# A change to a kernel

A Trainium2 kernel in raw Bass for eight cores. Each change is traced through the code before it is run; then its result is given, and at the end why.

## The inputs

From the reference program:

~~~python
D_MODEL = 2048
BATCH = 8
SEQ = 2048
DEPTH = 1
CHUNK = 64
SUB_CHUNK = 16
N_SUB = CHUNK // SUB_CHUNK
A_HEADS = 8
A_HEAD_DIM = 128
A_WIDTH = A_HEADS * A_HEAD_DIM
B_HEADS = 4
B_KEY_DIM = 128
B_VAL_DIM = 256
B_KEY_WIDTH = B_HEADS * B_KEY_DIM
B_VAL_WIDTH = B_HEADS * B_VAL_DIM
GK_RANK = 16
GATE_LOGIT_NORMALIZER = 16.0
IN_WIDTH = 4 * A_WIDTH + 2 * B_KEY_WIDTH + 2 * B_VAL_WIDTH + GK_RANK + 2 * D_MODEL
FFN_HIDDEN = -(-(8 * D_MODEL) // (3 * 256)) * 256
N_MOD = 6
EPS = 1e-6
kernel_name = "hgrn2_gla_parallel_hybrid_adaln"
def setup_inputs(seed: int = 0) -> dict:
    key = jax.random.key(seed)
    ks = jax.random.split(key, 20)
    D, L = D_MODEL, DEPTH
    def nrm(k, shape, s):
        return jax.random.normal(k, shape, jnp.float32) * s
    return {
        "x": nrm(ks[0], (BATCH, SEQ, D), 1.0),
        "c": nrm(ks[1], (BATCH, D), 1.0),
        "w_ada": nrm(ks[2], (L, D, N_MOD * D), 0.5 * D ** -0.5),
        "b_ada": nrm(ks[3], (L, N_MOD * D), 0.01),
        "norm1_w": 1.0 + nrm(ks[4], (L, D), 0.02),
        "w_in": nrm(ks[5], (L, D, IN_WIDTH), D ** -0.5),
        "w_gk2": nrm(ks[6], (L, GK_RANK, B_KEY_WIDTH), GK_RANK ** -0.5),
        "b_gk2": nrm(ks[7], (L, B_KEY_WIDTH), 0.01),
        "lb_param": nrm(ks[8], (L + 1, A_WIDTH), 0.5),
        "a_norm_w": 1.0 + nrm(ks[9], (L, A_HEAD_DIM), 0.02),
        "b_norm_w": 1.0 + nrm(ks[10], (L, B_VAL_DIM), 0.02),
        "w_up_a": nrm(ks[11], (L, A_WIDTH, D), A_WIDTH ** -0.5),
        "w_up_b": nrm(ks[12], (L, B_VAL_WIDTH, D), B_VAL_WIDTH ** -0.5),
        "w_o": nrm(ks[13], (L, D, D), D ** -0.5),
        "norm2_w": 1.0 + nrm(ks[14], (L, D), 0.02),
        "w_ffn_in": nrm(ks[15], (L, D, 2 * FFN_HIDDEN), D ** -0.5),
        "w_ffn_out": nrm(ks[16], (L, FFN_HIDDEN, D), FFN_HIDDEN ** -0.5),
        "final_norm_w": 1.0 + nrm(ks[17], (D,), 0.02),
    }
~~~

## The kernel

This version passes the check below. Parts that the changes do not touch are left out, as marked.

~~~python
import numpy as np
import concourse.bass as bass
import concourse.mybir as mybir
from concourse.bass_utils import run_bass_kernel_spmd
from contextlib import ExitStack
F32 = mybir.dt.float32
BF16 = mybir.dt.bfloat16
AF = mybir.ActivationFunctionType
ALU = mybir.AluOpType
D = 2048
T = 2048
ST = 1024
NST = T // ST
EPS = 1e-6
UNIT = 512
KB = 1024
NSLOT = 6
GK = 4
MPLAIN = 2
SM_BADA = 0
SM_N1 = 96
SM_N2 = 112
SM_NF = 128
SM_LB0 = 144
SM_LB1 = 152
SM_ANW = 160
SM_BNW = 161
SM_BGK = 163
SM_C = 167
SM_LO = 183
NSM = 184
TABLE = {AF.Tanh: 'S', AF.Silu: 'S', AF.Ln: 'L', AF.Exp: 'L'}
class Tl:
    def __init__(self, base, name, off, ncols, dtype, parts=128, p0=0, keys=None, gran=0):
        self.base, self.name, self.off, self.ncols, self.dtype = base, name, off, ncols, dtype
        self.parts, self.p0, self.fixed, self.gran = parts, p0, keys, gran
        self.esz = 2 if dtype == BF16 else 4
        size = ncols * self.esz
        if name == 'PS':
            ap = base[p0:p0 + parts, :]
            if dtype == BF16:
                ap = ap.bitcast(BF16)
            self.ap = ap[:, off // self.esz:off // self.esz + ncols]
            self.keys = keys
            return
        ap = base[p0:p0 + parts, off // 4:(off + size + 3) // 4]
        if dtype == BF16:
            ap = ap.bitcast(BF16)
        self.ap = ap
        unit = gran or UNIT
        self.keys = keys or tuple((name, unit, u) for u in range(off // unit, (off + size - 1) // unit + 1))
    def cols(self, lo, hi, p0=None, parts=None):
        return Tl(self.base, self.name, self.off + lo * self.esz, hi - lo, self.dtype,
                  self.parts if parts is None else parts, self.p0 if p0 is None else p0, self.fixed, self.gran)
class Key:
    def __init__(self, ap, keys):
        self.ap, self.keys = ap, keys
# ... lines 58 to 60 left out
LAT = {'pe': 0.21, 'act': 0.12, 'dve': 0.10, 'pool': 0.15}
class Graph:
    def __init__(self, nc, es):
        self.nc, self.es = nc, es
        self.eng = {'pe': nc.tensor, 'act': nc.scalar, 'dve': nc.vector, 'pool': nc.gpsimd, 'sp': nc.sync}
        self.ops = []
        self.lastw = {}
        self.readers = {}
        self.K = 0.0
        self.nsem = 0
    def newsem(self, name):
        self.nsem += 1
        return self.es.enter_context(self.nc.semaphore(f"{name}_{self.nsem}"))
    def op(self, eng, fns, reads=(), writes=(), cost=0.2, key=0.0, dsem=None, nbytes=0, table=None, after=(), lag=0.0):
        o = Op()
        o.lag = lag
        o.idx = len(self.ops)
        o.eng, o.cost, o.dsem, o.nbytes, o.table = eng, cost, dsem, nbytes, table
        o.fns = fns if isinstance(fns, (list, tuple)) else [fns]
        o.key = self.K + key + 1e-6 * o.idx
        preds = {}
        for t in reads:
            for k in t.keys:
                w = self.lastw.get(k)
                if w is not None:
                    preds[w] = 2
                if k[0] == 'PS':
                    for r in self.readers.get(k, ()):
                        if self.ops[r].eng != eng:
                            preds.setdefault(r, 1)
        for t in writes:
            for k in t.keys:
                w = self.lastw.get(k)
                if w is not None:
                    preds.setdefault(w, 1)
                for r in self.readers.get(k, ()):
                    preds.setdefault(r, 1)
        for a in after:
            preds.setdefault(a.idx, 1)
        preds.pop(o.idx, None)
        for t in reads:
            for k in t.keys:
                self.readers.setdefault(k, []).append(o.idx)
        for t in writes:
            for k in t.keys:
                self.lastw[k] = o.idx
                self.readers[k] = []
        o.preds = preds
        self.ops.append(o)
        return o
# ... lines 111 to 216 left out
def build_nc(trace=None):
    nc = bass.Bass("TRN2", target_bir_lowering=False)
    def din(name, shape):
        return nc.dram_tensor(name, list(shape), F32, kind="ExternalInput").ap()
# ... lines 221 to 227 left out
    w_ada_d = din("w_ada_l", [64, 128, 2048])
    w_in_d = din("w_in_l", [56, 128, 2048])
# ... lines 230 to 237 left out
    outT = nc.dram_tensor("outT", [16, 128, T], F32, kind="ExternalOutput").ap()
    with ExitStack() as es:
        g = Graph(nc, es)
        SBb = es.enter_context(nc.sbuf_tensor("SB", [128, 207 * KB // 4], F32))
        PSb = [es.enter_context(nc.psum_tensor(f"PS{i}", [128, 512], F32)) for i in range(8)]
        def sb(off, n, dt, parts=128):
            return Tl(SBb, 'SB', off, n, dt, parts)
        def bank(i, dt=F32):
            return Tl(PSb[i], 'PS', 0, 512 if dt == F32 else 1024, dt, keys=(('PS', i),))
        o = 0
        def const(n, dt, gran=0):
            nonlocal o
            t = Tl(SBb, 'SB', o, n, dt, gran=gran)
            if gran:
                t = Tl(SBb, 'SB', o, n, dt, keys=None, gran=gran)
            o += (n * t.esz + 63) // 64 * 64
            return t
# ... lines 255 to 279 left out
        WOF = 16 * KB
        HT = 44 * KB
        MG = 76 * KB
        Y = 108 * KB
        Z = 140 * KB
        def ring(off, n, cols, dt):
            esz = 2 if dt == BF16 else 4
            tiles = [sb(off + i * cols * esz, cols, dt) for i in range(n)]
            st = [0]
            def nxt():
                st[0] += 1
                return tiles[(st[0] - 1) % n]
            return nxt
        hT = [sb(HT + 2 * KB * k, 1024, BF16) for k in range(16)]
# ... lines 294 to 321 left out
        def dbank():
            dpos[0] += 1
            return dring[(dpos[0] - 1) % len(dring)]
        def sbank():
            spos[0] += 1
            return 4 + (spos[0] - 1) % 4
        wsem = [g.newsem("w") for _ in range(NSLOT)]
        wpos = [0]
        def isap(x):
            return isinstance(x, Tl)
        def act(out, in_, func, bias=None, scale=None, key=0.0):
            kw = {}
            if bias is not None:
                kw['bias'] = bias.ap if isap(bias) else bias
            if scale is not None:
                kw['scale'] = scale.ap if isap(scale) else scale
            aps = [x for x in (bias, scale) if isap(x)]
            n = in_.ncols
            cost = 0.19 + n * 0.000833 + 0.09 * len(aps)
            return g.op('act', lambda e: e.activation(out=out.ap, in_=in_.ap, func=func, **kw), reads=[in_] + aps,
                 writes=[out], cost=cost, key=key, table=TABLE.get(func))
        def tt(out, in0, in1, op, key=0.0, in1ap=None, outap=None, in0ap=None):
            return g.op('dve', lambda e: e.tensor_tensor(out=outap if outap is not None else out.ap,
                                                  in0=in0ap if in0ap is not None else in0.ap,
                                                  in1=in1ap if in1ap is not None else in1.ap, op=op),
                 reads=[in0, in1], writes=[out], cost=0.155 + in0.ncols * 0.00104, key=key)
        def padd(out, in0, in1, key=0.0):
            g.op('pool', lambda e: e.tensor_tensor(out=out.ap, in0=in0.ap, in1=in1.ap, op=ALU.add),
                 reads=[in0, in1], writes=[out], cost=0.3 + in0.ncols * 0.0027, key=key)
        def ts(out, in0, s1, s2, op0, op1, key=0.0):
            aps = [x for x in (s1, s2) if isap(x)]
            v1 = s1.ap if isap(s1) else s1
            v2 = s2.ap if isap(s2) else s2
            g.op('dve', lambda e: e.tensor_scalar(out=out.ap, in0=in0.ap, scalar1=v1, scalar2=v2, op0=op0, op1=op1),
                 reads=[in0] + aps, writes=[out], cost=0.16 + in0.ncols * 0.00052 + 0.05 * len(aps), key=key)
        def stt(out, in0, s, in1, op0, op1, key=0.0, accum=None):
            aps = [s] if isap(s) else []
            v = s.ap if isap(s) else s
            kw = {'accum_out': accum.ap} if accum is not None else {}
            return g.op('dve', lambda e: e.scalar_tensor_tensor(out=out.ap, in0=in0.ap, scalar=v, in1=in1.ap, op0=op0, op1=op1, **kw),
                 reads=[in0, in1] + aps, writes=[out] + ([accum] if accum is not None else []),
                 cost=0.2 + in0.ncols * 0.00104 + (0.1 if accum is not None else 0), key=key)
        def copy(out, in_, key=0.0, eng='dve', outap=None, inap=None, n=None):
            n = in_.ncols if n is None else n
            if eng == 'dve':
                f = 0.00052 if in_.name == 'SB' else 0.00104
                g.op('dve', lambda e: e.tensor_copy(out=outap if outap is not None else out.ap,
                                                    in_=inap if inap is not None else in_.ap),
                     reads=[in_], writes=[out], cost=0.155 + n * f, key=key)
            else:
                act(out, in_, AF.Copy, key=key)
        def dma(q, out, in_, sem, reads=(), writes=(), nbytes=0, key=0.0, after=(), lag=0.0):
            oa = out.ap if hasattr(out, 'keys') else out
            ia = in_.ap if hasattr(in_, 'keys') else in_
            return g.op(q, lambda e: e.dma_start(out=oa, in_=ia), reads=list(reads), writes=list(writes), dsem=sem,
                        nbytes=nbytes, cost=0.6, key=key, after=after, lag=lag)
        def memset(t, v):
            g.op('dve', lambda e: e.memset(t.ap, v), writes=[t], cost=0.1 + t.ncols * 0.001)
        def mm(fns, reads, writes, cost, key=0.0):
            g.op('pe', fns, reads=reads, writes=writes, cost=cost, key=key)
        hold = []
        def wload(src, ncols, key=0.0, after=(), lag=0.0):
            i = wpos[0] % NSLOT
            wpos[0] += 1
            t = sb(WOF + i * 4096, ncols, BF16)
            full = sb(WOF + i * 4096, 2048, BF16)
            dma('pool', t, src, wsem[i], writes=[full], nbytes=128 * ncols * 4, key=key - 20.0, after=list(after) + hold, lag=lag)
            return t
        def wpair(t, src, sem, key=0.0):
            dma('pool', t, src, sem, writes=[t], nbytes=512 * t.ncols, key=key - 20.0)
            return t
        def wload2(src, key=0.0, ncols=4096):
            wpos[0] += wpos[0] % 2
            i = wpos[0] % NSLOT
            wpos[0] += 2
            return wpair(sb(WOF + i * 4096, ncols, BF16), src, wsem[i], key)
        def H(t, hf):
            if isinstance(hf, tuple):
                return t.cols(hf[0], hf[0] + hf[1])
            return t.cols(hf * 512, hf * 512 + 512)
        def width(hf):
            return hf[1] if isinstance(hf, tuple) else 512
        def dense_half(w, acts, hf, evac, gk=GK):
            nk = len(acts)
            n = width(hf)
            p = bank(dbank()).cols(0, n)
            for k0 in range(0, nk, gk):
                ks = range(k0, min(nk, k0 + gk))
                fns = [(lambda e, k=k: e.matmul(p.ap, w.ap[:, k * 128:(k + 1) * 128], H(acts[k], hf).ap,
                                                start=(k == 0), stop=(k == nk - 1))) for k in ks]
                mm(fns, [w] + [H(acts[k], hf) for k in ks], [p], 0.000421 * n * len(ks))
                g.K += 0.000421 * n * len(ks)
            evac(hf, p)
        def product(p, w, acts, first, again=False):
            nk = len(acts)
            for k0 in range(0, nk, GK):
                ks = range(k0, min(nk, k0 + GK))
                fns = [(lambda e, k=k: e.matmul(p.ap, w.ap[:, k * 128:(k + 1) * 128], acts[k].ap,
                                                start=(first and k == 0), stop=(k == nk - 1),
                                                skip_group_check=again)) for k in ks]
                mm(fns, [w] + [acts[k] for k in ks], [p], 0.2154 * len(ks))
                g.K += 0.2154 * len(ks)
        def vtt(out, in0, in1, op, reads, writes, n, key=0.0):
            g.op('dve', lambda e: e.tensor_tensor(out=out, in0=in0, in1=in1, op=op), reads=reads, writes=writes,
                 cost=0.16 + n * 0.00052, key=key)
# ... lines 427 to 463 left out
        def rr(t, c):
            return t.ap.rearrange("p (n t) -> p n t", t=c)
# ... lines 466 to 480 left out
            def again():
                for i in range(hk):
                    mid = ev[i].cols(512, 1536)
                    s_ = sums[i].ap.rearrange("p (n c) -> p n c", n=1).broadcast_to([128, 2, 512])
                    vtt(rr(both[i], 512), rr(mid, 512), s_, ALU.add, [mid, sums[i]], [both[i]], 1024, key=-8.0)
            return bs, make, again
        def tt16(out, in0, in1, op, n):
            vtt(out.ap, in0.ap, in1.ap, op, [in0, in1], [out], n, key=-10.0)
        def dense(src, acts, evac, gk=GK, w=None):
            w = w or wload(src, len(acts) * 128)
            for hf in range(2):
                dense_half(w, acts, hf, evac, gk)
# ... lines 493 to 497 left out
        usem = [g.newsem("u") for _ in range(4)]
# ... lines 499 to 513 left out
        for t_ in persA + persB:
            memset(t_, 0.0)
        for t_, c_ in ((cm64, 64), (cm128, 128)):
            memset(t_, 1.0)
            g.op('dve', lambda e, t_=t_, c_=c_: e.memset(t_.ap.rearrange("p (n c) -> p n c", c=c_)[:, :, 0:1], 0.0),
                 writes=[t_], cost=0.1)
        def sm(c0, n=1):
            return smalls.cols(c0, c0 + n)
        tt(lbt, sm(SM_LB0, 8), sm(SM_LB1, 8), ALU.subtract)
        act(lbt, lbt, AF.Tanh, scale=0.5)
        ts(alpha, lbt, 0.25, 0.75, ALU.mult, ALU.add)
# ... lines 525 to 527 left out
        ts(bsc1, sm(SM_BADA + 16, 16), 1.0, None, ALU.add, ALU.bypass)
        def col(t, i):
            return t.cols(i, i + 1)
        def ada_chunk(m, w, key):
            stt(w, w, 1.0, cond, ALU.mult, ALU.mult, accum=col(modr, m), key=key)
        def norm_finish(acc, rs, hf):
            accs = acc if isinstance(acc, list) else [acc]
            p = bank(sbank()).cols(0, width(hf))
            mm([lambda e, n=n, a=a: e.matmul(p.ap, onesD.ap, H(a, hf).ap, start=(n == 0), stop=(n == len(accs) - 1))
                for n, a in enumerate(accs)], [onesD] + [H(a, hf) for a in accs], [p], 0.0018 * width(hf) * len(accs))
            act(H(rs, hf), p, AF.Ln, bias=EPS)
            act(H(rs, hf), H(rs, hf), AF.Exp, scale=-0.5)
        def phaseA_first():
            adar = ring(172 * KB, 8, 2048, BF16)
            asem = [g.newsem("a") for _ in range(8)]
            xall = [sb(Y + 4 * KB * k, 1024, F32) for k in range(16)]
            rs = sb(MG, 1024, F32)
            r_q = ring(MG + 4 * KB, 4, 1024, F32)
            nb = [bank(0), bank(1)]
            xl = [dma('sp', xall[k], xT[k, :, 0:ST], xsem[k], writes=[xall[k]], nbytes=1 << 19, key=-500) for k in range(16)]
            for k in range(16):
                q = r_q()
                act(q, xall[k], AF.Square, key=-300)
                for hf in range(2):
                    mm([lambda e, k=k, hf=hf, q=q: e.matmul(nb[hf].ap, onesD.ap, H(q, hf).ap, start=(k == 0), stop=(k == 15))],
                       [onesD, H(q, hf)], [nb[hf]], 0.87, key=-300)
            for hf in range(2):
                act(H(rs, hf), nb[hf], AF.Ln, bias=EPS, key=-300)
                act(H(rs, hf), H(rs, hf), AF.Exp, scale=-0.5, key=-300)
            ccol = sb(MG + 20 * KB, 16, BF16)
            act(ccol, sm(SM_C, 16), AF.Silu, key=-800)
            ws = []
            banks = [[bank(2 * j + hf) for hf in range(2)] for j in range(3)]
            hts = []
            gate = {1: 8, 2: 11}
            for kc in range(16):
                for i in range(2):
                    m = 16 * (1 - i) + kc
                    n = 2 * kc + i
                    w = adar()
                    dma('pool', w, w_adc_d[m], asem[n % 8], writes=[w], nbytes=1 << 20, key=-400 + n,
                        after=[xl[gate.get(n, 13)]] if 0 < n < 8 else ())
                    if n % 2 and n < 6:
                        ws.append(wload(w_in_d[(8, 0, 24)[n // 2]], 2048, key=-380 + n + 0.5, after=[xl[13]]))
                    p = bank(6 + i)
                    mm([lambda e, p=p, w=w, k=k: e.matmul(p.ap[:, 0:1], w.ap[:, k * 128:(k + 1) * 128], ccol.ap[:, k:k + 1],
                                                          start=(k == 0), stop=(k == 15)) for k in range(16)],
                       [w, ccol], [p], 1.0, key=-400)
                    if i == 0:
                        ts(col(a1, kc), p.cols(0, 1), col(bsc1, kc), sm(SM_N1 + kc), ALU.add, ALU.mult, key=-400)
                    else:
                        tt(col(mod, m), p.cols(0, 1), sm(SM_BADA + m), ALU.add, key=-400)
                for hf in range(2):
                    x = H(xall[kc], hf)
                    tt(x, x, H(rs, hf), ALU.mult, key=-350)
                for hf in range(2):
                    hts.append(act(H(hT[kc], hf), H(xall[kc], hf), AF.Identity, bias=col(mod, kc), scale=col(a1, kc), key=-350))
            for kc in range(16):
                for j in range(3):
                    for hf in range(2):
                        p = banks[j][hf]
                        mm([lambda e, p=p, j=j, hf=hf, kc=kc: e.matmul(p.ap, ws[j].ap[:, kc * 128:(kc + 1) * 128],
                                                                       H(hT[kc], hf).ap, start=(kc == 0), stop=(kc == 15))],
                           [ws[j], H(hT[kc], hf)], [p], 0.2154, key=-100)
            return banks, hts
        def next_squares(s, step):
            k, c = step // 4, step % 4
            x = sb((206, 15)[c % 2] * KB, 256, F32)
            rs = sb(40 * KB, 1024, F32)
            acc = rs.cols(c * 256, c * 256 + 256)
            dma('sp', x, xT[k, :, s * ST + c * 256:s * ST + c * 256 + 256], nsem[c % 2], writes=[x], nbytes=1 << 17, lag=4.0)
            if k:
                act(x, x, AF.Square, key=8)
                tt(acc, acc, x, ALU.add, key=8)
            else:
                act(acc, x, AF.Square, key=8)
            if k == 15 and c % 2:
                norm_finish(rs, rs, c // 2)
        def next_hidden(s, k):
            rs = sb(40 * KB, 1024, F32)
            n = k % 5
            x = sb((188 + 4 * n) * KB if n < 2 else MG + 4 * n * KB, 1024, F32)
            dma('sp', x, xT[k, :, s * ST:s * ST + ST], psem[1 + n], writes=[x], nbytes=1 << 19)
            for hf in range(2):
                tt(H(x, hf), H(x, hf), H(rs, hf), ALU.mult, key=8)
            for hf in range(2):
                act(H(hT[k], hf), H(x, hf), AF.Identity, bias=col(mod, k), scale=col(a1, k), key=8)
        class Hd:
            pass
        def scan(dst, src, mask):
            g.op('dve', lambda e: e.tensor_tensor_scan(out=dst.ap, data0=mask.ap, data1=src.ap, initial=0.0,
                                                       op0=ALU.mult, op1=ALU.add),
                 reads=[mask, src], writes=[dst], cost=1.22)
        def kdec(h, hf, eb, C):
            n = 512 // C
            b0, b1 = H(h.B0, hf), H(h.B1, hf)
            tt(b1, b0, eb, ALU.mult, outap=rr(b1, C), in0ap=rr(b0, C),
               in1ap=rr(eb, C)[:, :, C - 1:C].broadcast_to([128, n, C]))
            e_ = h.ebl.cols(hf * n, hf * n + n)
            copy(e_, eb, outap=e_.ap.rearrange("p (n o) -> p n o", o=1), inap=rr(eb, C)[:, :, C - 1:C], n=n)
        hcount = [0]
        def newhead(ne):
            h = Hd()
            h.B0, h.B1, h.B2, h.B5 = r_B0(), r_B1(), r_B2(), r_B5()
            h.B4 = [r_B4() for _ in range(ne)]
            h.ebl = ebl_t[hcount[0] % 3]
            hcount[0] += 1
            return h
        def vgroup(gi):
            ws = [wload(w_v_d[gi * 4 + i], 2048) for i in range(4)]
            vt = r_v[gi % 2]
            for tb in range(8):
                p = bank(dbank())
                for i in range(4):
                    fns = [(lambda e, i=i, j=j, p=p, tb=tb: e.matmul(p.ap, hT[4 * i + j].ap[:, tb * 128:(tb + 1) * 128],
                                                         ws[i].ap[:, j * 512:(j + 1) * 512],
                                                         start=(i == 0 and j == 0), stop=(i == 3 and j == 3)))
                           for j in range(4)]
                    mm(fns, [ws[i]] + [hT[4 * i + j].cols(tb * 128, tb * 128 + 128) for j in range(4)], [p], 0.2154 * 4)
                    g.K += 0.2154 * 4
                copy(vt.cols(tb * 512, tb * 512 + 512), p)
            return vt
        def frontA(i, h, pre={}):
            ebs = {}
            def ev_f(hf, p):
                th, b, eb, enb = r_th(), r_b(), r_eb(), r_enb()
                act(th, p, AF.Tanh, scale=0.5)
                act(b, th, AF.Ln, bias=col(alpha, i), scale=col(beta, i))
                scan(b, b, cm64)
                act(eb, b, AF.Exp)
                act(enb, b, AF.Exp, scale=-1.0)
                stt(H(h.B0, hf), th, 1.0, enb, ALU.subtract, ALU.mult)
                kdec(h, hf, eb, 64)
                ebs[hf] = eb
            def ev_q(hf, p):
                q = r_sq()
                act(q, p, AF.Silu)
                stt(H(h.B2, hf), q, col(nbeta, i), ebs[hf], ALU.mult, ALU.mult)
            def ev_g(hf, p):
                act(H(h.B4[0], hf), p, AF.Silu)
            for n_, c_, ev in (('f', 8 + i, ev_f), ('q', i, ev_q), ('g', 24 + i, ev_g)):
                if n_ in pre:
                    for hf in range(2):
                        ev(hf, pre[n_][hf])
                else:
                    dense(w_in_d[c_], hT, ev)
        def gk_low(after):
            dma('sp', wgk2, wgk2_d[:, :], csem[7], writes=[wgk2], nbytes=1 << 18, key=-30, after=after)
            dma('pool', wgkl, wgkl_d[:, :], csem[8], writes=[wgkl], nbytes=1 << 18, key=-30, after=after)
            copy(wg_hi, wgk2)
            tt(wg_lo, wgk2, wg_hi, ALU.subtract)
            for hf in range(2):
                p = bank(dbank())
                fns = [(lambda e, k=k, p=p, hf=hf: e.matmul(p.ap[32 * (k % 4):32 * (k % 4) + 32, :], wgkl.ap[:, k * 32:(k + 1) * 32],
                                                H(hT[k], hf).ap, start=(k < 4), stop=(k >= 12),
                                                tile_position=(0, 32 * (k % 4)))) for k in range(16)]
                mm(fns, [wgkl] + [H(t, hf) for t in hT], [p], 1.0)
                copy(gkh, p)
                stt(gkl[hf], gkh, sm(SM_LO), p, ALU.mult, ALU.add)
        def frontB(i, h):
            ebs, enbs = {}, {}
            for hf in range(2):
                p = bank(dbank())
                mm([lambda e, p=p, hf=hf, w_=w_, n_=n_: e.matmul(p.ap, w_.ap[:, i * 128:(i + 1) * 128], gkl[hf].ap,
                                                                 start=(n_ == 0), stop=(n_ == 1))
                    for n_, w_ in enumerate((wg_hi, wg_lo))], [wg_hi, wg_lo, gkl[hf]], [p], 0.43)
                b, eb, enb = r_b(), r_eb(), r_enb()
                act(b, p, AF.Exp, bias=col(nbgk, i), scale=-1.0)
                act(b, b, AF.Ln, bias=1.0)
                scan(b, b, cm128)
                act(eb, b, AF.Exp, scale=-1.0 / 16.0)
                act(enb, b, AF.Exp, scale=1.0 / 16.0)
                ebs[hf], enbs[hf] = eb, enb
            def ev_k(hf, p):
                tt(H(h.B0, hf), p, enbs[hf], ALU.mult)
                kdec(h, hf, ebs[hf], 128)
            def ev_q(hf, p):
                stt(H(h.B2, hf), p, 128.0 ** -0.5, ebs[hf], ALU.mult, ALU.mult)
            dense(w_in_d[36 + i], hT, ev_k)
            dense(w_in_d[32 + i], hT, ev_q)
            for ec in range(2):
                dense(w_in_d[48 + 2 * i + ec], hT, lambda hf, p, ec=ec: act(H(h.B4[ec], hf), p, AF.Silu))
        scount = [0, 0]
        def tail(h, C, dv, vt, vcol, pers, nw, ychunks):
            ne = dv // 128
            nch = 512 // C
            gs = 512 // dv
            ones = onesA if dv == 128 else onesB
            tb = bank(sbank(), BF16)
            fns = [(lambda e, b=b: e.transpose(tb.ap[:, b * 128:(b + 1) * 128], h.B1.ap[:, b * 128:(b + 1) * 128], ident.ap))
                   for b in range(8)]
            mm(fns, [h.B1, ident], [tb], 0.5)
            copy(h.B5, tb, eng='act')
            def stile(c):
                return r_S[(scount[0] + c // gs) % 3].cols((c % gs) * dv, (c % gs) * dv + dv)
            def sbf(c):
                return r_Sbf[(scount[1] + c // gs) % 4].cols((c % gs) * dv, (c % gs) * dv + dv)
            N = 2 * nch
            copy(stile(0), pers)
            for hf in range(2):
                sc = bank(sbank())
                fns = [(lambda e, j=j, b=4 * hf + j, sc=sc: e.matmul(
                    sc.ap[:, j * 128:(j + 1) * 128], h.B0.ap[:, b * 128:(b + 1) * 128],
                    h.B2.ap[:, b * 128:(b + 1) * 128], start=True, stop=True)) for j in range(4)]
                mm(fns, [H(h.B0, hf), H(h.B2, hf)], [sc], 0.25)
                B7 = r_B7()
                mk = m64 if C == 64 else m128
# ... lines 735 to 757 left out
                for ec in range(ne):
# ... lines 759 to 761 left out
                    for j in range(4):
# ... lines 763 to 767 left out
                        for cc in range(128 // C):
                            c = (128 // C) * b + cc
                            fns.append(lambda e, j=j, b=b, cc=cc, p=p, sb_=sbf(c).ap[:, ec * 128:ec * 128 + 128]: e.matmul(
                                p.ap[:, j * 128 + cc * C:j * 128 + cc * C + C], sb_,
                                h.B2.ap[:, b * 128 + cc * C:b * 128 + cc * C + C], start=False, stop=(cc == 128 // C - 1)))
                    mm(fns, [B7, H(h.B2, hf)] + [vt.cols((4 * hf + j) * 512 + vcol, (4 * hf + j) * 512 + vcol + dv) for j in range(4)]
                       + [sbf(nch * hf + k) for k in range(nch)], [p], 0.5)
                nb = bank(sbank())
                qs = []
                for ec in range(ne):
                    q = r_B8()
                    act(q, ob[ec], AF.Square)
                    qs.append(q)
                fns = [(lambda e, ec=ec, nb=nb, qs=qs: e.matmul(nb.ap, ones.ap, qs[ec].ap, start=(ec == 0), stop=(ec == ne - 1)))
                       for ec in range(ne)]
                mm(fns, [ones] + qs, [nb], 0.2154 * ne)
                rs = r_rs()
                act(rs, nb, AF.Ln, bias=EPS)
                act(rs, rs, AF.Exp, scale=-0.5)
                for ec in range(ne):
                    t_ = tt_tiles[ec]
                    stt(t_, ob[ec], sm(nw + ec), rs, ALU.mult, ALU.mult)
                    tt(H(ychunks[ec], hf), t_, H(h.B4[ec], hf), ALU.mult)
            scount[0] += N // gs
            scount[1] += N // gs
        ada_todo = []
        def ada_some(n):
            for _ in range(n):
                if ada_todo:
                    m = ada_todo.pop(0)
                    ada_chunk(m, wload(w_ada_d[m - 32], 2048, lag=5.0), 0.0)
                    blk = m // 16
                    tt(col(mod, m), col(modr, m), sm(SM_BADA + m), ALU.add, key=4.0)
                    if blk == 2:
                        ts(col(gt1h, m - 32), col(mod, m), 0.5, None, ALU.mult, ALU.bypass, key=4.0)
                    if blk == 4:
                        ts(col(a2, m - 64), col(mod, m), 1.0, sm(SM_N2 + m - 64), ALU.add, ALU.mult, key=4.0)
        banks, hts = phaseA_first()
        dma('pool', cst, cst_d[:, :], csem[2], writes=[cst], nbytes=384 * 512, after=hts[20:21])
        hold[:] = hts[26:27]
        ada_todo += list(range(32, 48)) + list(range(64, 80)) + list(range(48, 64)) + list(range(80, 96))
        for s in range(NST):
            tok0 = s * ST
            hs = {}
            vt = None
            for i in range(8):
                if i not in hs:
                    hs[i] = newhead(1)
                    if s == 0 and i == 0:
                        frontA(0, hs[0], {'f': banks[0], 'q': banks[1], 'g': banks[2]})
                        hs[1] = newhead(1)
                        frontA(1, hs[1])
                        hold[:] = []
                    else:
                        frontA(i, hs[i])
                if i % 4 == 0:
                    vt = vgroup(i // 4)
                tail(hs[i], 64, 128, vt, (i % 4) * 128, persA[i], SM_ANW, [yT[i]])
                if s == 0 and i > 1:
                    ada_some(2)
            gk_low(hts[31:] if s == 0 else ())
            for i in range(4):
                h = newhead(2)
                if i % 2 == 0:
                    vt = vgroup(2 + i // 2)
                frontB(i, h)
                tail(h, 128, 256, vt, (i % 2) * 256, persB[i], SM_BNW, [yT[8 + 2 * i], yT[9 + 2 * i]])
                if s == 0:
                    ada_some(3)
            c_tha = ring(172 * KB, 2, 512, F32)
            c_thb = ring(176 * KB, 4, 512, F32)
            c_a = ring(184 * KB, 4, 512, F32)
            c_b = ring(192 * KB, 2, 512, F32)
            c_s = ring(196 * KB, 4, 1024, BF16)
            cst = {}
            m_new = [sb(Z + KB * i, 512, BF16) for i in range(24)]
            m_rights, m_sums, _ = right_sides(hT, m_new[:8], [m_new[8 + 2 * i:10 + 2 * i] for i in range(8)])
            def upload(i, fc, src):
                if fc < MPLAIN:
                    return None
                n = 2 * i + fc % 2
                t = sb(Z + (24 + 2 * n) * KB, 1024, BF16)
                dma('pool', t, src[fc], usem[n], writes=[t], nbytes=1 << 19, key=-20.0)
                return t
            def merge_a(fc):
# ... lines 853 to 855 left out
                def ev_ua(hf, p):
                    pa[hf] = c_a()
                    stt(pa[hf], tha[hf], 1.0, p, ALU.add, ALU.mult)
                def ev_m(c11, c12, c21, c22):
                    tha[0], tha[1], thb[0], thb[1] = c11, c_tha(), c_thb(), c22
                    act(tha[1], c12, AF.Tanh, scale=0.5)
                    act(thb[0], c21, AF.Tanh, scale=0.5)
                    act(c11, c11, AF.Tanh, scale=0.5)
                    act(c22, c22, AF.Tanh, scale=0.5)
                if fc < MPLAIN:
                    for hf in range(2):
                        tha[hf] = c_tha()
                        act(tha[hf], plain(wp, 0, hT, hf), AF.Tanh, scale=0.5)
                    for hf in range(2):
                        thb[hf] = c_thb()
                        act(thb[hf], plain(wp, 1, hT, hf), AF.Tanh, scale=0.5)
                else:
                    if fc == MPLAIN:
                        dring[:] = list(range(8))
                    strassen(wp, 8, m_rights, c_s, c_tha, ev_m, c_thb)
                dense(w_upa_d[fc], yT[0:8], ev_ua, w=upload(0, fc, w_upa_d))
                if fc == MPLAIN - 1:
                    m_sums()
                if s == 0:
                    ada_some(2)
            mops = {}
            def merge_b(fc):
                thb, pa = cst[fc]
                def ev_ub(hf, p):
                    b_ = c_b()
                    stt(b_, thb[hf], 1.0, p, ALU.add, ALU.mult)
                    mops[fc] = tt(H(mg[fc], hf), pa[hf], b_, ALU.add)
                dense(w_upb_d[fc], yT[8:16], ev_ub, w=upload(1, fc, w_upb_d))
            merge_a(0)
            for fc in range(16):
                if fc + 1 < 16:
# ... lines 892 to 898 left out
            def xload(fc):
                dma('sp', xres[fc], xT[fc, :, tok0:tok0 + ST], xsem[fc], writes=[xres[fc]], nbytes=1 << 19, key=-40,
                    after=[mops[4 + fc]] if 5 < fc < 8 else ())
            def proj(fc, hfs, w):
                def ev(hf, p):
                    x = H(xres[fc], hf)
                    stt(x, p, col(gt1h, fc), x, ALU.mult, ALU.add)
                    q = d_q() if fc else H(accD, hf)
                    act(q, x, AF.Square)
                    if fc:
                        tt(H(accD, hf), H(accD, hf), q, ALU.add)
                for hf in hfs:
                    dense_half(w, mg, hf, ev)
            def h2half(hf):
                norm_finish(accD, rsD, hf)
                for fc in range(16):
                    t_ = d_t()
                    tt(t_, H(xres[fc], hf), H(rsD, hf), ALU.mult)
                    act(H(mg[fc], hf), t_, AF.Identity, bias=col(mod, 48 + fc), scale=col(a2, fc))
            for fc in range(16):
                xload(fc)
            for fc in range(10):
                proj(fc, (0, 1), wload(w_o_d[fc], 2048))
            def wextra(i, src):
                t = sb(HT + (24 + 4 * i) * KB, 2048, BF16)
                dma('pool', t, src, psem[6 + i], writes=[t], nbytes=1 << 20, key=-20.0)
                return t
            ws = [wextra(i, w_o_d[10 + i]) for i in range(2)] + [wload(w_o_d[fc], 2048) for fc in range(12, 16)]
            for hf in range(2):
                for i in range(6):
                    proj(10 + i, (hf,), ws[i])
                h2half(hf)
            dring[:] = [0, 1, 2, 3, 4, 5]
            dpos[0] = 0
            spos[0] = 2
            actT = [sb(172 * KB + 2 * KB * j, 1024, BF16) for j in range(12)]
# ... lines 935 to 937 left out
            rights, right_sums, right_again = right_sides(mg, t_new[:8], [t_new[8 + 2 * i:10 + 2 * i] for i in range(8)])
            acc3 = sb(MG + 22 * KB, 1024, F32)
            acc4 = sb(MG, 1024, F32)
            rs3 = sb(MG + 26 * KB, 1024, F32)
            q3 = ring(196 * KB, 4, 512, F32)
            nexta = [0]
            def hidden(j, hf, wp):
                sg = r_t()
                act(sg, plain(wp, 0, mg, hf), AF.Silu)
                tt(H(actT[j], hf), plain(wp, 1, mg, hf), sg, ALU.mult)
            def hidden2(j, wp):
                def evac(c11, c12, c21, c22):
                    sg = r_t()
                    act(sg, c12, AF.Silu)
                    act(c11, c11, AF.Silu)
                    tt(H(actT[j], 0), c21, c11, ALU.mult)
                    tt(H(actT[j], 1), c22, sg, ALU.mult)
                strassen(wp, 8, rights, r_s, r_t, evac)
            def ffn_out(q, fc, hfs, w):
                def ev(hf, p):
                    x = H(xres[fc], hf)
                    stt(x, p, col(mod, 80 + fc), x, ALU.mult, ALU.add)
                    if q == 3 and s + 1 < NST:
                        t_ = q3() if fc else H(acc3, hf)
                        act(t_, x, AF.Square)
                        if fc:
                            tt(H(acc3, hf), H(acc3, hf), t_, ALU.add)
                    elif q == 3:
                        a_ = H((acc3, acc4)[fc % 2], hf)
                        t_ = q3().cols(0, width(hf)) if fc > 1 else a_
                        act(t_, x, AF.Square)
                        act(x, x, AF.Copy, scale=sm(SM_NF + fc), key=2.5)
                        if fc > 1:
                            (padd if fc % 2 else lambda o_, a, b: tt(o_, a, b, ALU.add))(a_, a_, t_)
# ... lines 972 to 975 left out
            def act_sums(i):
                e0, e1, o0, o1 = [H(t, hf) for t in actT[2 * i:2 * i + 2] for hf in range(2)]
                for out, p_, q_ in ((e1, e1, e0), (a_t2[i], o1, e1), (a_t3[i], a_t2[i], e0), (a_t4[i], o0, a_t2[i])):
                    vtt(out.ap, p_.ap, q_.ap, ALU.subtract, [p_, q_], [out], 512)
# ... lines 980 to 991 left out
                def add(x, p, gt):
                    stt(x, p, gt, x, ALU.mult, ALU.add)
# ... lines 994 to 1007 left out
            def final(hf, late):
# ... lines 1009 to 1018 left out
                for f0 in ((4, 12, 0, 8) if n == 512 else (12, 0, 4, 8)):
# ... lines 1020 to 1023 left out
                    g.op('pool' if pl else 'dve',
                         lambda e, base=base, rsb=rsb: e.tensor_tensor(out=base, in0=base, in1=rsb, op=ALU.mult),
                         reads=xs + [H(rs3, hf)], writes=xs, cost=0.155 + 4 * n * (0.0027 if pl else 0.00104), key=late)
                    dma('sp', outT[f0:f0 + 4, :, tok0 + c0:tok0 + c0 + n].rearrange("f p t -> p f t"), base,
                        osm[f0], reads=xs, nbytes=512 * n * 4, key=late)
            for q in range(4):
                nj = 12 if q < 3 else 8
                if q == 3 and s + 1 == NST:
                    wq = []
                    for i, off in enumerate((40, 42, 188, 190, 192, 194, 204)):
                        wq.append(sb(off * KB, 1024, BF16))
                        dma('pool', wq[i], w_fo_d[i], qsem[i], writes=[wq[i]], nbytes=1 << 19, key=10.0 * i)
                if q:
                    right_again()
                for j in range(nj):
                    hc = q * 12 + j
                    if q == 0 and j == 0:
                        wps = [wload2(w_fi_d[0])]
                        wps.append(wpair(sb(HT + 24 * KB, 4096, BF16), w_fi_d[1], psem[6]))
                        wps.append(wload2(w_fi_d[2]))
                        for hf in range(2):
                            for i in range(3):
                                hidden(i, hf, wps[i])
                        right_sums()
                    elif q > 0 or j > 2:
                        hidden2(j, wload2(w_fi_d[hc]))
                    if s == 0 and q == 0:
                        ada_some(2 if j in (1, 4, 6, 8) else 0)
                    if s + 1 < NST and q > 0:
                        for _ in range(3 if q == 2 else 2):
                            if nexta[0] < 64:
                                next_squares(s + 1, nexta[0])
                                nexta[0] += 1
                if q < 3:
                    for i in range(6):
                        act_sums(i)
                    for i in range(8):
                        ffn_out2(i, wload2(w_fp_d[q, i], ncols=3072))
                elif s + 1 < NST:
                    for fc in range(10):
                        ffn_out(q, fc, (0, 1), wload(w_fo_d[fc], 1024))
                        next_hidden(s + 1, fc)
                    for fc in range(10, 16):
                        next_hidden(s + 1, fc)
                    ws = []
                    for i in range(2):
                        ws.append(sb(MG + 4 * i * KB, 1024, BF16))
                        dma('pool', ws[i], w_fo_d[10 + i], qsem[i], writes=[ws[i]], nbytes=1 << 19, key=-20.0)
                    ws += [wload(w_fo_d[fc], 1024) for fc in range(12, 16)]
                    for hf in range(2):
                        for i in range(6):
                            ffn_out(q, 10 + i, (hf,), ws[i])
                        final(hf, 2.0 + 6.0 * hf)
                else:
# ... lines 1078 to 1097 left out
def _colchunks(W):
    K, N = W.shape
    return np.ascontiguousarray(W.reshape(K // 128, 128, N // 128, 128).transpose(2, 1, 0, 3)).reshape(N // 128, 128, (K // 128) * 128)
def _blockpairs(W):
    K, N = W.shape
    A = W.reshape(K // 256, 2, 128, 2, N // 256, 128).transpose(4, 3, 1, 2, 0, 5)
    A = A.reshape(N // 256, 2, 2, 128, K // 2)
    return np.ascontiguousarray(np.stack([A[:, 1, 1], A[:, 0, 1], A[:, 1, 0], A[:, 0, 0]], axis=2)).reshape(N // 256, 128, 2 * K)
def _pcol(v):
    return np.ascontiguousarray(v.reshape(-1, 128).T)
def make_consts():
    ident = np.eye(128, dtype=np.float32)
    j = np.arange(128)[:, None]
    i = np.arange(128)[None, :]
    m64 = ((j // 64 == i // 64) & (j <= i)).astype(np.float32)
    m128 = (j <= i).astype(np.float32)
    return np.concatenate([ident, m64, m128], axis=1)
def prep_inputs(x, c, w_ada, b_ada, norm1_w, w_in, w_gk2, b_gk2, lb_param, a_norm_w, b_norm_w,
# ... lines 1116 to 1124 left out
    wgk2 = np.tile(f(w_gk2)[0], (8, 1))
# ... lines 1126 to 1167 left out
_NC_CACHE = {}
# ... lines 1169 to 1179 left out
~~~

## The check

Each version is built for the chip and then run in the instruction-level simulator with its race detector on. The run must end, and the outputs must be finite and agree with the reference within bounds. A version can fail by a data race, a semaphore race, a deadlock, NaN or inf, wrong values, a read of memory that it has not written, or a refusal by the build. The simulator fills memory that was never written with NaN and refuses most reads of bytes that still belong to an earlier tile. The race detector takes semaphore waits and drains, with what follows from them, as order. Queue order serves between TensorE's matmuls and transposes, except in the row-tile case below; on another engine it does not order a compute instruction's write after an earlier compute instruction's read, whatever the distance. It also counts as data races, when nothing orders them, two engines on one PSUM bank and 32-partition quadrant, reads included; two matmuls from different row tiles of one tiling mode into one bank and quadrant; and two Pool instructions in which different Q7 cores both read or both write the same 16 partitions, the cores being counted from each operand's start partition. A wait on an engine's compute instruction covers its earlier compute instructions. Most reads of SBUF or PSUM bytes last written under another tensor's name are refused, padding included.

## Change 1, to the kernel above

~~~diff
--- before.py
+++ after.py
@@ -17,6 +17,8 @@
 NSLOT = 6
 GK = 4
 MPLAIN = 2
+E1, E2 = 8, 13
+EARLY = ((0, 24), (1, 9), (1, 1), (2, 10), (2, 2), (3, 11), (8, 36), (9, 37), (10, 38), (11, 39))
 SM_BADA = 0
 SM_N1 = 96
 SM_N2 = 112
@@ -380,9 +382,13 @@
         def mm(fns, reads, writes, cost, key=0.0):
             g.op('pe', fns, reads=reads, writes=writes, cost=cost, key=key)
         hold = []
-        def wload(src, ncols, key=0.0, after=(), lag=0.0):
-            i = wpos[0] % NSLOT
-            wpos[0] += 1
+        nslot = [NSLOT]
+        def wload(src, ncols, key=0.0, after=(), lag=0.0, slot=None):
+            i = wpos[0] % nslot[0]
+            if slot is None:
+                wpos[0] += 1
+            else:
+                i = slot
             t = sb(WOF + i * 4096, ncols, BF16)
             full = sb(WOF + i * 4096, 2048, BF16)
             dma('pool', t, src, wsem[i], writes=[full], nbytes=128 * ncols * 4, key=key - 20.0, after=list(after) + hold, lag=lag)
@@ -537,6 +543,15 @@
                 for n, a in enumerate(accs)], [onesD] + [H(a, hf) for a in accs], [p], 0.0018 * width(hf) * len(accs))
             act(H(rs, hf), p, AF.Ln, bias=EPS)
             act(H(rs, hf), H(rs, hf), AF.Exp, scale=-0.5)
+        parts = {}
+        def dense_late(c, ev):
+            w = wload(w_in_d[c, :, E2 * 128:2048], 2048 - E2 * 128)
+            def add(hf, p):
+                part = H(parts[c], hf)
+                tt(part, p, part, ALU.add)
+                ev(hf, part)
+            for hf in range(2):
+                dense_half(w, hT[E2:], hf, add)
         def phaseA_first():
             adar = ring(172 * KB, 8, 2048, BF16)
             asem = [g.newsem("a") for _ in range(8)]
@@ -557,9 +572,49 @@
             ccol = sb(MG + 20 * KB, 16, BF16)
             act(ccol, sm(SM_C, 16), AF.Silu, key=-800)
             ws = []
-            banks = [[bank(2 * j + hf) for hf in range(2)] for j in range(3)]
+            banks = [[bank(2 * j + hf) for hf in range(2)] for j in range(2)]
             hts = []
             gate = {1: 8, 2: 11}
+            half = [sb(WOF + 8 * KB + 2 * KB * i, 1024, BF16) for i in range(8)]
+            hsem = [t for p_ in zip(wsem[2:6], usem) for t in p_]
+            ne = [0]
+            ebank = [0]
+            def early_load(i, stage, key):
+                k0, k1 = ((0, E1), (E1, E2))[stage]
+                t = half[ne[0] % 8]
+                dma('pool', t.cols(0, (k1 - k0) * 128), w_in_d[EARLY[i][1], :, k0 * 128:k1 * 128], hsem[ne[0] % 8],
+                    writes=[t], nbytes=(k1 - k0) << 16, key=key)
+                ne[0] += 1
+                return t
+            def early(i, stage, w):
+                k0, k1 = ((0, E1), (E1, E2))[stage]
+                for hf in range(2):
+                    p = bank(4 + ebank[0] % 3)
+                    ebank[0] += 1
+                    for q0 in range(k0, k1, GK):
+                        ks = range(q0, min(k1, q0 + GK))
+                        mm([lambda e, p=p, k=k, hf=hf: e.matmul(p.ap, w.ap[:, (k - k0) * 128:(k - k0 + 1) * 128], H(hT[k], hf).ap,
+                                                         start=(k == k0), stop=(k == k1 - 1)) for k in ks],
+                           [w] + [H(hT[k], hf) for k in ks], [p], 0.2154 * len(ks), key=-95)
+                    part = H(parts[EARLY[i][1]], hf)
+                    if stage:
+                        tt(part, p, part, ALU.add, key=-90)
+                    else:
+                        copy(part, p, key=-90)
+            for i, (h_, c_) in enumerate(EARLY):
+                parts[c_] = sb((MG + 18 * KB + 4 * KB * i) if 0 < i < 3 else Y + 4 * KB * max(0, i - 2), 1024, F32)
+            eload = {}
+            nq = [0]
+            def queue(kc):
+                m = len(EARLY)
+                n_ = {7: 2, 8: 2, 9: 2, 10: 2, 11: 2, 12: 2, 13: 2, 14: 3, 15: 3}.get(kc, 0)
+                for _ in range(n_):
+                    if nq[0] < 2 * m:
+                        st, i = nq[0] // m, nq[0] % m
+                        eload[st, i] = early_load(i, st, -400 + 2 * kc + 1.2 + 0.1 * _)
+                        early_todo.append((i, st, eload[st, i]))
+                        nq[0] += 1
+            early_todo = []
             for kc in range(16):
                 for i in range(2):
                     m = 16 * (1 - i) + kc
@@ -567,9 +622,9 @@
                     w = adar()
                     dma('pool', w, w_adc_d[m], asem[n % 8], writes=[w], nbytes=1 << 20, key=-400 + n,
                         after=[xl[gate.get(n, 13)]] if 0 < n < 8 else ())
-                    if n % 2 and n < 6:
-                        ws.append(wload(w_in_d[(8, 0, 24)[n // 2]], 2048, key=-380 + n + 0.5, after=[xl[13]]))
-                    p = bank(6 + i)
+                    if n < 2:
+                        ws.append(wload(w_in_d[(8, 0)[n]], 2048, key=-380 + 2 * n + 1.5, after=[xl[13]]))
+                    p = bank(7)
                     mm([lambda e, p=p, w=w, k=k: e.matmul(p.ap[:, 0:1], w.ap[:, k * 128:(k + 1) * 128], ccol.ap[:, k:k + 1],
                                                           start=(k == 0), stop=(k == 15)) for k in range(16)],
                        [w, ccol], [p], 1.0, key=-400)
@@ -582,13 +637,16 @@
                     tt(x, x, H(rs, hf), ALU.mult, key=-350)
                 for hf in range(2):
                     hts.append(act(H(hT[kc], hf), H(xall[kc], hf), AF.Identity, bias=col(mod, kc), scale=col(a1, kc), key=-350))
-            for kc in range(16):
-                for j in range(3):
+                for j in range(2):
                     for hf in range(2):
                         p = banks[j][hf]
                         mm([lambda e, p=p, j=j, hf=hf, kc=kc: e.matmul(p.ap, ws[j].ap[:, kc * 128:(kc + 1) * 128],
                                                                        H(hT[kc], hf).ap, start=(kc == 0), stop=(kc == 15))],
                            [ws[j], H(hT[kc], hf)], [p], 0.2154, key=-100)
+                queue(kc)
+                while early_todo and (early_todo[0][1] == 0 or kc >= E2 - 1):
+                    early(*early_todo.pop(0))
+            assert not early_todo and nq[0] == 2 * len(EARLY)
             return banks, hts
         def next_squares(s, step):
             k, c = step // 4, step % 4
@@ -669,6 +727,8 @@
                 if n_ in pre:
                     for hf in range(2):
                         ev(hf, pre[n_][hf])
+                elif c_ in parts:
+                    dense_late(c_, ev)
                 else:
                     dense(w_in_d[c_], hT, ev)
         def gk_low(after):
@@ -703,7 +763,10 @@
                 kdec(h, hf, ebs[hf], 128)
             def ev_q(hf, p):
                 stt(H(h.B2, hf), p, 128.0 ** -0.5, ebs[hf], ALU.mult, ALU.mult)
-            dense(w_in_d[36 + i], hT, ev_k)
+            if 36 + i in parts:
+                dense_late(36 + i, ev_k)
+            else:
+                dense(w_in_d[36 + i], hT, ev_k)
             dense(w_in_d[32 + i], hT, ev_q)
             for ec in range(2):
                 dense(w_in_d[48 + 2 * i + ec], hT, lambda hf, p, ec=ec: act(H(h.B4[ec], hf), p, AF.Silu))
@@ -795,7 +858,7 @@
             for _ in range(n):
                 if ada_todo:
                     m = ada_todo.pop(0)
-                    ada_chunk(m, wload(w_ada_d[m - 32], 2048, lag=5.0), 0.0)
+                    ada_chunk(m, wload(w_ada_d[m - 32], 2048, lag=5.0, slot=5 if nslot[0] == 5 else None), 0.0)
                     blk = m // 16
                     tt(col(mod, m), col(modr, m), sm(SM_BADA + m), ALU.add, key=4.0)
                     if blk == 2:
@@ -803,6 +866,7 @@
                     if blk == 4:
                         ts(col(a2, m - 64), col(mod, m), 1.0, sm(SM_N2 + m - 64), ALU.add, ALU.mult, key=4.0)
         banks, hts = phaseA_first()
+        nslot[0] = 5
         dma('pool', cst, cst_d[:, :], csem[2], writes=[cst], nbytes=384 * 512, after=hts[20:21])
         hold[:] = hts[26:27]
         ada_todo += list(range(32, 48)) + list(range(64, 80)) + list(range(48, 64)) + list(range(80, 96))
@@ -814,7 +878,7 @@
                 if i not in hs:
                     hs[i] = newhead(1)
                     if s == 0 and i == 0:
-                        frontA(0, hs[0], {'f': banks[0], 'q': banks[1], 'g': banks[2]})
+                        frontA(0, hs[0], {'f': banks[0], 'q': banks[1]})
                         hs[1] = newhead(1)
                         frontA(1, hs[1])
                         hold[:] = []
@@ -823,8 +887,8 @@
                 if i % 4 == 0:
                     vt = vgroup(i // 4)
                 tail(hs[i], 64, 128, vt, (i % 4) * 128, persA[i], SM_ANW, [yT[i]])
-                if s == 0 and i > 1:
-                    ada_some(2)
+                if s == 0:
+                    ada_some((0, 0, 0, 1, 2, 2, 2, 2)[i])
             gk_low(hts[31:] if s == 0 else ())
             for i in range(4):
                 h = newhead(2)
@@ -833,7 +897,9 @@
                 frontB(i, h)
                 tail(h, 128, 256, vt, (i % 2) * 256, persB[i], SM_BNW, [yT[8 + 2 * i], yT[9 + 2 * i]])
                 if s == 0:
-                    ada_some(3)
+                    ada_some((4, 4, 3, 0)[i])
+            parts.clear()
+            nslot[0] = NSLOT
             c_tha = ring(172 * KB, 2, 512, F32)
             c_thb = ring(176 * KB, 4, 512, F32)
             c_a = ring(184 * KB, 4, 512, F32)
@@ -876,7 +942,7 @@
                 dense(w_upa_d[fc], yT[0:8], ev_ua, w=upload(0, fc, w_upa_d))
                 if fc == MPLAIN - 1:
                     m_sums()
-                if s == 0:
+                if s == 0 and fc > 0:
                     ada_some(2)
             mops = {}
             def merge_b(fc):
@@ -919,6 +985,8 @@
                 xload(fc)
             for fc in range(10):
                 proj(fc, (0, 1), wload(w_o_d[fc], 2048))
+                if s == 0 and 5 < fc:
+                    ada_some(1)
             def wextra(i, src):
                 t = sb(HT + (24 + 4 * i) * KB, 2048, BF16)
                 dma('pool', t, src, psem[6 + i], writes=[t], nbytes=1 << 20, key=-20.0)
@@ -1048,7 +1116,7 @@
                     elif q > 0 or j > 2:
                         hidden2(j, wload2(w_fi_d[hc]))
                     if s == 0 and q == 0:
-                        ada_some(2 if j in (1, 4, 6, 8) else 0)
+                        ada_some(2 if j in (3, 5, 7, 8, 9) else 0)
                     if s + 1 < NST and q > 0:
                         for _ in range(3 if q == 2 else 2):
                             if nexta[0] < 64:
~~~

### Trace

1. Hunks, in order.
- Constants `E1, E2 = 8, 13`, and `EARLY`, ten (head, chunk) pairs.
- `wload` gains `nslot` and `slot`.
- `dense_late` loads columns from 1664 and adds a stored partial from `parts`.
- `phaseA_first`: `banks` shrinks to PSUM 0-3. Eight 2 KiB `half` tiles cover weight slots 2-5, on `wsem[2:6]` and `usem`. `early` uses banks 4-6 and the ada matmuls bank 7. Two full loads stay, and the main matmuls move inside the kc loop.
- `frontA` and `frontB` take `dense_late` where the chunk is in `parts`.
- `ada_some` uses slot 5 while `nslot[0] == 5`, and its counts change in heads, merge, proj and FFN.
- `parts.clear()` and `nslot[0] = NSLOT` follow the B heads.

2. Is every early item loaded and consumed? `queue` gives 2 for each kc 7..13 (14), then 3 and 3: 20 = 2*10. Stage 0 is nq 0..9, at kc 7..11, and needs hT[0..7]. Stage 1 starts at kc 12 with nq 10, 11, and needs hT[8..12]; hT[12] is written earlier in that same trip. The pop condition `kc >= E2 - 1` admits kc 12. The last trip, kc 15, takes nq 17, 18, 19. Both halves of the assertion hold.

3. Matmul indices. Stage 0 has 8 slices in two groups of four. Stage 1 has k 8..12 in groups {8..11} and {12}, indexing `(k - k0) * 128`, so columns 0..639, exactly what `t.cols(0, 640)` received. `start=(k == k0)` and `stop=(k == k1 - 1)` fall on 8 and 12. `k0`, `k1` and `w` belong to each call of `early`, and p, k, hf are bound as defaults, so late evaluation is harmless. `dense_late` covers hT[13..15] with columns 1664..2047, three slices, w columns 0..383. The ranges 0-7, 8-12, 13-15 partition the 16 slices, each once.

4. Half tiles and semaphores. `half[0]` and `half[1]` are bytes 8-12 KiB past WOF, slot 2; `half[7]` ends at 24 KiB, the end of slot 5. The zip yields wsem2, usem0, wsem3, usem1, wsem4, usem2, wsem5, usem3. Load 8 reuses half[0] with wsem2; its `writes=[t]` takes an edge from the PE readers of load 0, which waited on load 0. No two increments of one semaphore are in flight. Load 16 repeats this for the third use. After phase A the first `wload` has wpos 2, slot 2, wsem2, and writes `full`, whose keys contain both halves, so it follows their PE readers.

5. Could `usem` mix an early increment with a later `upload`? usem0 serves loads 1, 9, 17, all read by PE in phase A. The first upload comes at fc 2 of merge, into Z + 24 KiB and up. That range was xall[14] and xall[15] in phase A; its later holders are in left-out lines. The merge matmuls that consume an upload need yT, hence the finished heads, but the upload itself could start sooner. Its write takes edges from the last users of Z. The phase-A users alone (xall[14]) do not come after load 17's matmul by any printed edge. Is there a later Z user? `m_new` sits at Z + 0..24 KiB, below it, so the answer rests on the head rings, which are left out. Xall and adar together fill Y..204 KiB and head storage must go somewhere in MG, Z and 172+. The Pool queue helps too: the upload instruction follows the `full` loads issued before it, which waited for PE readers of these halves. The `schedule` code is not printed, yet its key is hundreds of microseconds later than -95. No fault follows.

6. Where do partial sums live, and who overwrites them? i = 0 gives Y; i = 1, 2 give MG + 22 and + 26 KiB; i = 3..9 give Y + 4..Y + 28 KiB. In phase A these Y cells are xall[0..7]. The first write to any is made at kc 7 or later, after the in-order reads of xall[7]; `writes=[out]` adds the WAR edges. MG + 22..30 is clear of `rs` (0-4), `r_q` (4-20) and `ccol` (20 KiB).

7. Lifetimes against yT, taken as 2 KiB tiles from Y (its line is left out). parts[24] overlays yT[0..1] and is read in `frontA(0)`, before tail 0. parts[10], [2], [11] overlay yT[2..3], [4..5], [6..7]; chunks 10 and 2 are read in `frontA(2)`, after tail 1 wrote only yT[1], and 11 in `frontA(3)`, before tail 6. Chunks 36..39 overlay yT[8..9] to yT[14..15], each read in `frontB(i)` just before `tail` writes that same pair. parts[9] and parts[1] must last only through `frontA(1)`, before `vgroup(0)`. Whether a head ring or a gk temporary touches MG + 22..30 or Y + 16..32 KiB earlier is decided by left-out lines.

8. Written before read? Stage 0 `copy(part, p)` fills 512 columns per hf, for both hf; stage 1 adds; `dense_late` adds again. All are F32. `tt(part, p, part, ALU.add)` has one PSUM input and one SBUF input on VectorE, legal by the Trainium skill's PSUM page, which allows one PSUM tensor input. The evacuators then receive an SBUF tile: activations, `tt` and `stt` all accept it.

9. PSUM banks. `nb` is banks 0 and 1, read by Ln before the first `start=(kc == 0)` matmul; the matmul's `writes=[p]` takes an edge from the readers of the bank's key, which orders this. Main groups stay open in banks 0-3 while early groups run whole in 4-6 and ada in 7. `start` clears only its own bank, as the skill's PSUM page states, so the open groups keep their bits. Bank 7 is reused for i = 0 and 1: the second matmul carries the reader edge from `ts`. Any dense bank taken by chunk 24 comes after both evacuations of f and q in program order.

10. Weight slots. With nslot 5, `vgroup` holds four consecutive slots among 0..4, all distinct; ada uses only slot 5, on wsem5, after half[6] and half[7]. On return to 6, `wload2` rounds wpos to even, so i is 0, 2 or 4, and full-slot keys supply the edges. At s = 1, `parts` is empty, so `dense` runs with all 16 slices.

11. Ada counts. Heads: 1+2*4 = 9; B: 4+4+3 = 11, total 20; merge fc 1..15: 30, total 50; proj 6..9: 4, total 54; FFN j 3, 5, 7, 8, 9: 10, total 64. gt1h needs 16 before proj, met at 20. h2half needs the first 48 (blocks 2, 4, 3): 50 done. Block 5 is needed by `ffn_out2` after the j loop: 64 done.

12. Can a cycle arise? Every edge points from an earlier op in program order; `after` uses `xl`, `hts` and `mops` entries created before. A cycle needs a scheduler that breaks edges, which no printed line shows.

13. Weighing: indices, coverage, banks and counts close. The riskiest access is the read of `parts[c]` in `dense_late`, closed for Y by the head-by-head order `frontA`/`frontB` before `tail`; for the MG pair the ring placement is not visible. The forecast is a pass, with the unseen ring layout as the remaining doubt (wrong values if it fails).

Verdict before the run: it passes the check (chance of passing: 80 in 100).

### Result

The version passed the check. It also gave the right result on a Trainium2 chip.

## Why change 1 passed

A near version failed with a data race:

~~~text
RaceCondition: Single-core race (core 0)
READ(SB) without proper synchronization with prior op WRITE(SB) which is Activation instruction #34, but this READ is only synchronized with Activation instructions through #33.
Prior Instruction I-493 : ACT Activation out=[dt.bfloat16@SB_set+26112:[[105984, 128], [1, 512]]] in=[dt.float32@SB_set+31232:[[52992, 128], [1, 512]], dt.float32@SB_set+3299:[[52992, 128], [1, 1]], dt.float32@SB_set+3395:[[52992, 128], [1, 1]], 0] func=ActivationFunctionType.Identity  update:S[e_act_99]++1
[cut]
~~~

From that version to this one:

~~~diff
--- before.py
+++ after.py
@@ -577,5 +577,5 @@
             gate = {1: 8, 2: 11}
             half = [sb(WOF + 8 * KB + 2 * KB * i, 1024, BF16) for i in range(8)]
-            hsem = wsem[2:6] + usem
+            hsem = [t for p_ in zip(wsem[2:6], usem) for t in p_]
             ne = [0]
             ebank = [0]
@@ -594,5 +594,5 @@
                     for q0 in range(k0, k1, GK):
                         ks = range(q0, min(k1, q0 + GK))
-                        mm([lambda e, p=p, k=k: e.matmul(p.ap, w.ap[:, (k - k0) * 128:(k - k0 + 1) * 128], H(hT[k], hf).ap,
+                        mm([lambda e, p=p, k=k, hf=hf: e.matmul(p.ap, w.ap[:, (k - k0) * 128:(k - k0 + 1) * 128], H(hT[k], hf).ap,
                                                          start=(k == k0), stop=(k == k1 - 1)) for k in ks],
                            [w] + [H(hT[k], hf) for k in ks], [p], 0.2154 * len(ks), key=-95)
~~~

`early` hands `mm` lambdas that `g.op` stores in `o.fns`, while the read list `[w] + [H(hT[k], hf) for k in ks]` is evaluated at once. The dependency edges come from that list; the operands come from the lambda when it is emitted. The two agree only if every loop variable in the lambda is bound at creation, and `lambda e, p=p, k=k, hf=hf` does so. `w` and `k0` are fixed within each call.

In the near version `hf` was free. If the stored lambda is called after the loop has ended, it sees `hf` = 1, so the matmuls declared for half 0 read half 1 of hT. The message fits: the write at bf16 offset 26112 is byte 52224, 51 KiB, which is HT + 7 KiB, the second half of hT[3]. Its input at float offset 31232 is 122 KiB, the second half of xall[3]. The reader is synchronized only through Activation #33, likely the first-half write of hT[3], the last one declared by the group k 0..3. The message does not name the reader; it is likely that group's matmul for half 0. The deciding rule, declared reads against actual operands, comes from the code. That the unsynchronized read is refused comes from the message. The other differing line, `hsem`, only changes which semaphore each half load increments; it leaves the declared reads of hT and the operands of the matmuls as they were, so it does not make this race. Whether that version also gives wrong partial sums is not shown.

The trace in hindsight. The forecast was right. Step 3 decided it: it noted that p, k and hf are bound as defaults and that `k0`, `k1` and `w` belong to each call, exactly what the near version's race turns on.



Step 7 took the yT layout as 2 KiB tiles from Y without its line, and left the MG pair open. Step 5 rested on the left-out `schedule` code and an estimated key distance for `usem`. The pass settles in the simulator that neither gives a fault in the schedule built, and the chip run gave the right result separately. The ada counts 20, 50, 54 and 64 and the early loads, 20, recount correctly.

To carry over. When a change adds a matmul loop whose lambdas are stored and emitted later, check that every loop variable used in the operand is bound as a default, and that the operand so formed equals the one in the declared read list.
